# A change to a kernel

A Trainium2 kernel in raw Bass. Each change is traced through the code before it is run; then its result is given, and at the end why.

## The inputs

From the reference program:

~~~python
D_MODEL = 1024
BATCH = 1
SEQ = 256
DEPTH = 2
CHUNK = 64
Q_BLOCK = 128
CONV_WIDTH = 1024
CONV_GROUPS = 16
CONV_K = 3
MLA_HEADS = 16
QK_NOPE = 64
QK_ROPE = 32
V_DIM = 64
Q_LORA = 256
KV_LORA = 128
ROPE_THETA = 10000.0
N_BRANCH = 2
D_FF_DENSE = 2816
N_EXPERTS = 8
TOP_K = 2
D_FF_EXPERT = 1792
N_DENSE = (DEPTH + 1) // 2
N_MOE = DEPTH // 2
EPS = 1e-6
IN_SIZES = (CONV_WIDTH, CONV_WIDTH, CONV_WIDTH, Q_LORA, KV_LORA + QK_ROPE, N_BRANCH * D_MODEL)
IN_COLS = sum(IN_SIZES)
kernel_name = "hybrid_shortconv_mla_moe_trunk"
_drawn_inputs = setup_inputs
def setup_inputs(seed: int = 0) -> dict:
    key = jax.random.key(seed)
    ks = jax.random.split(key, 32)
    def nrm(k, shape, fan_in):
        return jax.random.normal(k, shape, jnp.float32) * (fan_in ** -0.5)
    def gain(k, shape):
        return 1.0 + 0.05 * jax.random.normal(k, shape, jnp.float32)
    x = jax.random.normal(ks[0], (BATCH, SEQ, D_MODEL), jnp.float32)
    offset = jax.random.randint(ks[1], (BATCH,), 0, 64, dtype=jnp.int32) * CHUNK
    positions = offset[:, None] + jnp.arange(SEQ, dtype=jnp.int32)[None, :]
    H = MLA_HEADS
    return {
        "x": x,
        "positions": positions,
        "norm_mix": gain(ks[2], (DEPTH, D_MODEL)),
        "w_in": nrm(ks[3], (DEPTH, D_MODEL, IN_COLS), D_MODEL),
        "b_gate": 0.02 * jax.random.normal(ks[4], (DEPTH, N_BRANCH * D_MODEL), jnp.float32),
        "conv_w": nrm(ks[5], (DEPTH, CONV_K, 1, CONV_WIDTH), CONV_K),
        "w_conv_out": nrm(ks[6], (DEPTH, CONV_WIDTH, D_MODEL), CONV_WIDTH),
        "norm_q": gain(ks[7], (DEPTH, Q_LORA)),
        "norm_kv": gain(ks[8], (DEPTH, KV_LORA)),
        "w_uq": nrm(ks[9], (DEPTH, Q_LORA, H * (QK_NOPE + QK_ROPE)), Q_LORA),
        "w_ukv": nrm(ks[10], (DEPTH, KV_LORA, H * (QK_NOPE + V_DIM)), KV_LORA),
        "w_attn_out": nrm(ks[11], (DEPTH, H * V_DIM, D_MODEL), H * V_DIM),
        "w_mix_out": nrm(ks[12], (DEPTH, D_MODEL, D_MODEL), D_MODEL),
        "norm_ffn": gain(ks[13], (DEPTH, D_MODEL)),
        "dense_w_gate": nrm(ks[14], (N_DENSE, D_MODEL, D_FF_DENSE), D_MODEL),
        "dense_w_up": nrm(ks[15], (N_DENSE, D_MODEL, D_FF_DENSE), D_MODEL),
        "dense_w_down": nrm(ks[16], (N_DENSE, D_FF_DENSE, D_MODEL), D_FF_DENSE),
        "router_w": nrm(ks[17], (N_MOE, D_MODEL, N_EXPERTS), D_MODEL),
        "moe_w_gate": nrm(ks[18], (N_MOE, N_EXPERTS, D_MODEL, D_FF_EXPERT), D_MODEL),
        "moe_w_up": nrm(ks[19], (N_MOE, N_EXPERTS, D_MODEL, D_FF_EXPERT), D_MODEL),
        "moe_w_down": nrm(ks[20], (N_MOE, N_EXPERTS, D_FF_EXPERT, D_MODEL), D_FF_EXPERT),
        "norm_final": gain(ks[21], (D_MODEL,)),
    }
def setup_inputs(seed=0):
    import zlib
    import numpy as np
    out = dict(_drawn_inputs(seed))
    spreads = {}
    factors = {'norm_q': 2.828, 'norm_kv': 3.466}
    for name, (base, spread) in spreads.items():
        noise = np.random.default_rng([zlib.crc32(name.encode()), seed]).standard_normal(out[name].shape)
        drawn = base * np.exp(spread * noise) if base else spread * noise
        out[name] = __import__('jax').numpy.asarray(drawn.astype(out[name].dtype))
    for name, factor in factors.items():
        out[name] = (out[name] * factor).astype(out[name].dtype)
    return out
~~~

## The kernel

This version passes the check below. Parts that the changes do not touch are left out, as marked.

~~~python
from contextlib import ExitStack
import concourse.bass as bass
import numpy as np
from concourse import mybir
F32 = mybir.dt.float32
F32R = mybir.dt.float32r
I32 = mybir.dt.int32
U32 = mybir.dt.uint32
ACT = mybir.ActivationFunctionType
ALU = mybir.AluOpType
AX = mybir.AxisListType.X
ds = bass.ds
P = 128
D = 1024
KC = D // P
S = 256
NT = S // P
DEPTH = 2
CHUNK = 64
CONV_K = 3
HEADS, NOPE, ROPE, VD = 16, 64, 32, 64
# ... lines 22 to 31 left out
NB = 512
# ... lines 33 to 35 left out
G_CHUNKS = ((0, 3), (3, 3), (6, 2))
COL_B, COL_C, COL_U, COL_LAT, COL_G = 0, D, 2 * D, 3 * D, 3 * D + LAT
BLK_LAT, BLK_CU, BLK_B, BLK_GATE0, BLK_UQ, BLK_UKV, BLK_CONV, BLK_GATE, BLK_CONV1, BLK_ATT, BLK_MIX, MIXER = (
# ... lines 39 to 42 left out
SLAB_SIZES = tuple(n * NB for _, n in G_CHUNKS)
# ... lines 44 to 67 left out
HALF = F_EXPERT // 2
HN, HK = HALF // 2, HALF // P
# ... lines 70 to 98 left out
def build_trunk(nc, x, positions, norm_mix, w_in, b_gate, conv_w, w_conv_out, norm_q, norm_kv, w_uq, w_ukv,
# ... lines 100 to 102 left out
    with ctx:
# ... lines 104 to 117 left out
        def sem(name):
            return ctx.enter_context(nc.semaphore(name))
# ... lines 120 to 123 left out
        aT_hi = place("aT_hi", [P, KC, S], F32R)
        aT_lo = place("aT_lo", [P, KC, S], F32R)
        ident = place("ident", [P, P])
# ... lines 127 to 129 left out
        COL_LAT_GAIN, COL_NORM = DEPTH * CONV_K * KC, DEPTH * (CONV_K * KC + LC)
        NCOL = COL_NORM + 2 * DEPTH * KC
        cols = place("cols", [P, NCOL])
# ... lines 133 to 142 left out
        gain0 = small[:, 52:52 + KC]
# ... lines 144 to 155 left out
        (proj, zT, q, k, v, sg_buf, hid_buf, hT_hi_buf, hT_lo_buf, rt, gain, sel, selT, slot_no, token_slot, chosen, tri, ones, tri_r, ones_r, counts, flag, iota_i, ang, turns, rowc, row0, pos_i, posf, freq) = regions(
# ... lines 157 to 166 left out
            [("ang", [P, 4, NT, RH]), ("turns", [P, 4, NT, RH]), ("rowc", [NCOL, P]), ("row0", [KC, P]),
             ("pos_i", [P, NT], I32), ("posf", [P, NT]), ("freq", [P, RH])])
        sg, hid = (b[:, 0:NT * HB].rearrange("p (t n) -> p t n", n=HB) for b in (sg_buf, hid_buf))
        hT_hi, hT_lo = (b[:, 0:HC * S].rearrange("p (c s) -> p c s", s=S) for b in (hT_hi_buf, hT_lo_buf))
# ... lines 171 to 173 left out
        acc = proj[:, 1, :, :].rearrange("p t (c s) -> p (t c) s", s=S)
        hT = mixed[:, :, :].rearrange("p t (c s) -> p (t c) s", s=S)
        bT_hi, bT_lo = place("bT_hi", [P, KC, S], F32R), place("bT_lo", [P, KC, S], F32R)
        p_buf, pT = place("p_buf", [P, 3 * P]), place("pT", [P, 3 * P])
        qkT, s_buf = mixed[:, 0, NB:2 * NB], mixed[:, 1, NB:NB + 3 * P]
        x_hiT, x_loT = (aT_hi, bT_hi), (aT_lo, bT_lo)
        rope_t = mixed[:, 0, :].rearrange("p (n h d) -> p n h d", n=4, h=HEADS)
        assert at[0] <= nc.sbuf_usable_end, at[0] - nc.sbuf_usable_end
# ... lines 182 to 199 stand in the diff
        lat_squared, lat_rstd_made, lat_scaled, lat_tr, lat_hi, lat_lo = (sem(n) for n in (
            "lat_squared", "lat_rstd_made", "lat_scaled", "lat_tr", "lat_hi", "lat_lo"))
        z_made, z_tr, z_in, b_tr, prod_made, prod_hi, prod_lo = (sem(n) for n in (
            "z_made", "z_tr", "z_in", "b_tr", "prod_made", "prod_hi", "prod_lo"))
        heads_ready, kv_act, qk_tr, qk_in, s_made, max_made, p_made, p_tr, p_in, o_made, o_in = (sem(n) for n in (
            "heads_ready", "kv_act", "qk_tr", "qk_in", "s_made", "max_made", "p_made", "p_tr", "p_in", "o_made", "o_in"))
        inv_made, gate_made, m_made = (sem(n) for n in ("inv_made", "gate_made", "m_made"))
        gu_made, silu_made, hid_made, hid_tr, hT_hi_made, hT_lo_made, h_new = (sem(n) for n in (
            "gu_made", "silu_made", "hid_made", "hid_tr", "hT_hi_made", "hT_lo_made", "h_new"))
        xn_hi_made, xn_lo_made, chosen_made, ranks_made, iota_made, flag_made, sel_made, x_hi_tr, x_lo_tr, x_hi_in, x_lo_in, selT_tr, selT_in, y_hi_made, y_lo_made, back_made = (
            sem(n) for n in ("xn_hi_made", "xn_lo_made", "chosen_made", "ranks_made", "iota_made", "flag_made", "sel_made", "x_hi_tr", "x_lo_tr",
                             "x_hi_in", "x_lo_in", "selT_tr", "selT_in", "y_hi_made", "y_lo_made", "back_made"))
        e_raw_in = [sem(f"e_raw_in{s}") for s in range(RAW_SLOTS)]
        e_hi_made, e_lo_made, e_used, e_silu_made, e_hid_made, e_hid_tr, e_hT_hi_made, e_hT_lo_made = (sem(n) for n in (
            "e_hi_made", "e_lo_made", "e_used", "e_silu_made", "e_hid_made", "e_hid_tr", "e_hT_hi_made", "e_hT_lo_made"))
        logits_made, lmax_made, lexp_made, rw_scaled, hT_act, hT_dve, ones_made, angle_made, sines_made = (sem(n) for n in (
            "logits_made", "lmax_made", "lexp_made", "rw_scaled", "hT_act", "hT_dve", "ones_made", "angle_made", "sines_made"))
        down_made, dve_link, pool_link, stored = (sem(n) for n in ("down_made", "dve_link", "pool_link", "stored"))
# ... lines 218 to 221 left out
        OUTS = 1 + PAIRS
        def by_dve(pair, t):
            return pair == PAIR_GATE0 or pair >= PAIR_GATE or (t == 0 and PAIR_UKV <= pair < PAIR_CONV)
        def wait_read(eng, L, pair, t):
            mine = [by_dve(p, t) == by_dve(pair, t) for p in range(PAIRS)]
# ... lines 227 to 234 stand in the diff
            else:
                eng.wait_ge(h_new, (4, 4 + 4 * EXPERTS)[N // 2 - 1])
        def tap_col(L, n, c):
            at_col = (L * CONV_K + n) * KC + c
            return cols[:, at_col:at_col + 1]
        def latent_gain_col(L, c):
            at_col = COL_LAT_GAIN + (2 * L + c if c < 2 else 2 * DEPTH + L)
            return cols[:, at_col:at_col + 1]
        FIRST = [(c, j, c - c0) for j, (c0, n) in enumerate(G_CHUNKS) for c in range(c0, c0 + n)]
        LAST_OF = {c0 + n - 1: j for j, (c0, n) in enumerate(G_CHUNKS)}
        def norm_gain_col(N, c):
            if N == 0:
                return gain0[:, c:c + 1]
            at_col = COL_NORM + (N % 2 * DEPTH + N // 2) * KC + c
            return cols[:, at_col:at_col + 1]
        def wait_out(eng, L, pair, t):
            if pair == PAIR_UKV and t == 1:
                pair, t = pair + 1, 0
            if t == 0:
                eng.wait_ge(out_made, OUTS * L + 1 + pair + 1)
            else:
                b, j = ((BLK_CU + pair, 2) if pair < PAIR_UQ else (BLK_UQ, pair - PAIR_UQ) if pair < PAIR_UKV else
                        (BLK_UKV, pair - PAIR_UKV - 1) if pair < PAIR_CONV else (BLK_CONV + pair - PAIR_CONV, 2))
                eng.wait_ge(used[j], MIX[L] + b + 1)
        def wait_pair_free(eng, L, pair, t):
            if pair >= 2:
                wait_read(eng, L, pair - 2, t)
# ... lines 262 to 268 left out
        def wait_x_read(eng, r, what):
            kind, n, q = what
            if kind == "hidden":
                eng.wait_ge(e_hT_lo_made, 2 * (STEPS * r + n) + q + 1)
            elif kind == "tokens_hi":
                eng.wait_ge(x_hi_in, 4 * (EXPERTS // 2 * r + n) + q + 1)
            elif kind == "tokens_lo":
                eng.wait_ge(x_lo_in, 4 * (EXPERTS // 2 * r + n) + q + 1)
            elif kind == "sel":
                eng.wait_ge(selT_in, EXPERTS // 2 * r + n + 1)
            else:
                eng.wait_ge(h_new, 4 + 4 * (EXPERTS * r + n) + q + 1)
        def second_round(eng, round_of, after=None):
            eng.wait_ge(flag_made, 1)
# ... lines 283 to 289 left out
        def _(sp):
            loaded_reg = sp.alloc_register("loaded")
            def load(b, j, first, parts, settled=False):
# ... lines 293 to 298 left out
                if settled or b >= 2:
                    sp.wait_ge(lo_made[j], b - 1)
                if settled or b >= 1:
                    sp.wait_ge(raw_in[j], loaded)
                for dst, src in parts:
                    sp.dma_start(dst, src).then_inc(raw_in[j], 16)
            def slot(b, j, n, width):
                return raw[:, b % 2, j, 0:n * width].rearrange("p (c n) -> p c n", n=width)
            def slab(b, first, w, col, width=NB):
                for j, (c0, n) in enumerate(G_CHUNKS):
                    load(b, j, first, [(slot(b, j, n, width), w[:, c0:c0 + n, col:col + width])])
# ... lines 310 to 317 left out
                load(b, 2, first, [(slot(b, 2, HC, D), w_down[:, ds(i * HC, HC), :])], True)
            def ffn(F, first, n, w_gate, w_up, w_down):
                gate_up(F, 0, first, w_gate, w_up, True)
                with sp.Fori(1, n) as i:
                    gate_up(F + i, i, first, w_gate, w_up, True)
# ... lines 323 to 335 stand in the diff
                    slab(B + BLK_LAT, B, w_in_c, COL_LAT, LAT)
                for s, col in enumerate((COL_C, COL_C + NB, COL_U, COL_U + NB, COL_B, COL_B + NB)):
                    slab(B + BLK_CU + s, B, w_in_c, col)
                slab(B + BLK_GATE0, B, w_in_c, COL_G)
                for j in range(3):
                    b = B + BLK_UQ
                    load(b, j, B, [(slot(b, j, 2, NB), chunks(w_uq[L])[:, :, j * NB:(j + 1) * NB])])
                for j, (c0, n) in enumerate(((0, 2), (2, 1), (3, 1))):
                    b = B + BLK_UKV
                    load(b, j, B, [(raw[:, b % 2, j, 0:n * NB], w_ukv[L][:, c0 * NB:(c0 + n) * NB])])
                slab(B + BLK_CONV, B, chunks(w_conv_out[L]), 0)
                for g in range(1, 4):
                    slab(B + GATE_BLK[g], B, w_in_c, COL_G + g * NB)
                slab(B + BLK_CONV1, B, chunks(w_conv_out[L]), NB)
# ... lines 350 to 355 left out
                else:
                    def expert_loads(r):
                        for i in range(PER_ROUND * r, PER_ROUND * (r + 1)):
                            _, k, n = GRANULES[i]
                            if RAW_BEFORE[i] is None:
                                s = (i + RAW_SLOTS // 2) % RAW_SLOTS
                                sp.wait_ge(lo_made[s % 6 // 2], MIX[1] + (BLK_MIX, BLK_MIX + 1)[s < RAW_SLOTS // 2] + 1)
                            else:
                                sp.wait_ge(e_lo_made, RAW_BEFORE[i] + 1)
                            if n < GU_N:
                                w, c, col = (moe_w_gate, moe_w_up)[n // KC][0], n % KC, k % 2 * HALF
                                src = w[k // 2, c * P:(c + 1) * P, col:col + HALF]
                            else:
                                row = ((k - 1) % 2 * HK + n - GU_N) * P
                                src = moe_w_down[0][(k - 1) // 2, row:row + P, :]
                            sp.dma_start(raw_of(i), src).then_inc(e_raw_in[i % RAW_SLOTS], 16)
                    expert_loads(0)
                    second_round(sp, expert_loads)
            for t in range(NT):
                sp.wait_ge(xs_made, t + 1)
                sp.dma_start(out[0, t * P:(t + 1) * P, :], xs[:, t, :]).then_inc(stored, 16)
            sp.wait_ge(stored, 16 * NT)
        @block.gpsimd
        def _(pool):
# ... lines 380 to 399 left out
            def norm_root(N):
                pool.wait_ge(sq_act, N + 1)
                pool.wait_ge(sq_dve, N + 1)
                link(pool.tensor_scalar(var, sq_sum, 1.0 / D, EPS, ALU.mult, ALU.add))
                pool.tensor_tensor(rstd[N], var, minus_half[:, 0:2], ALU.pow).then_inc(rstd_made, 1)
# ... lines 405 to 409 left out
            for L in range(DEPTH):
# ... lines 411 to 417 left out
                for n in range(2):
                    pool.tensor_tensor(lat_rstd[:, 2 * n:2 * n + 2], lat_rstd[:, 2 * n:2 * n + 2], rstd[2 * L],
                                       ALU.mult).then_inc(lat_rstd_made, 1)
                pool.wait_ge(o_made, HEADS * (L + 1))
                if L == 1:
                    pool.dma_start(gain[:, :], norm_final.partition_broadcast(P)).then_inc(gain_in, 16)
                    pool.iota(iota_i[:, :], pattern=[[1, S]], base=1, channel_multiplier=0).then_inc(iota_made, 1)
# ... lines 425 to 434 left out
        def _(act):
            def hi(b, j, n, first, settled=False):
                act.wait_ge(raw_in[j], raw_value(b, j, first))
                if settled or b >= 1:
                    reader, value = free_after(b, j) if isinstance(b, int) else (j, b)
                    act.wait_ge(used[reader], value)
                act.activation(w_hi[:, weight_slot(b, j), 0:n], raw[:, b % 2, j, 0:n], ACT.Copy).then_inc(hi_made[j], 1)
            def his(L, b):
                first = MIX[L] if b < MIXER else FFN[L]
                for j in range(3 if b < MIXER else 2):
                    hi(MIX[L] + b, j, mixer_sizes(b)[j], first)
            def square_tile(N):
                wait_residual(act, N)
                act.activation(xs[:, 0, :], h[:, 0, :], ACT.Square, accum_out=sq_sum[:, 0:1]).then_inc(sq_act, 1)
            def transposed_hi(use, dst, banks=range(4)):
                for n in banks:
# ... lines 451 to 461 stand in the diff
                for t in range(NT):
                    wait_out(act, L, pair, t)
                    act.activation(dst(t), bank[2 * (pair % 2) + t][:, :], ACT.Copy,
                                   scale=rstd[2 * L][:, t:t + 1] if pair < PAIR_UQ else 1.0).then_inc(act_out[t], 1)
            def mixer(L):
                B = MIX[L]
# ... lines 468 to 487 stand in the diff
                    for n, (a, b) in enumerate(((0, Q_LORA), (Q_LORA, Q_LORA + KV_LORA))):
                        act.activation(mixed[:, t, a:b], bank[B_LAT + t][:, a:b], ACT.Square, scale=rstd[2 * L][:, t:t + 1],
                                       accum_out=lat_sq[:, 2 * n + t:2 * n + t + 1]).then_inc(lat_squared, 1)
                for t in range(NT):
                    act.activation(mixed[:, t, LAT - ROPE:LAT], bank[B_LAT + t][:, LAT - ROPE:LAT], ACT.Copy,
                                   scale=rstd[2 * L][:, t:t + 1]).then_inc(lat_scaled, 1)
                act.wait_ge(lat_rstd_made, 2 * (L + 1))
                for t in range(NT):
                    for n, (a, b) in enumerate(((0, Q_LORA), (Q_LORA, Q_LORA + KV_LORA))):
                        act.activation(mixed[:, t, a:b], bank[B_LAT + t][:, a:b], ACT.Copy,
                                       scale=lat_rstd[:, 2 * n + t:2 * n + t + 1]).then_inc(lat_scaled, 1)
                for p in range(6):
                    if p < 5:
                        his(L, BLK_CU + p + 1)
# ... lines 502 to 505 left out
                    if p == 1:
                        for c in range(LC):
                            act.wait_ge(lat_tr, 2 * L + (1 if c < 2 else 2))
                            act.activation(lT_hi[:, c, :], bank[B_LT + c // 2][:, c % 2 * S:(c % 2 + 1) * S], ACT.Copy,
                                           scale=latent_gain_col(L, c)).then_inc(lat_hi, 1)
                    if p == 4:
                        for n in range(4):
                            act.wait_ge(z_tr, 4 * L + n + 1)
                            act.activation(zT[:, 2 * n:2 * n + 2, :], bank[B_T + n][:, :].rearrange("p (c s) -> p c s", s=S),
                                           ACT.Copy).then_inc(z_in, 1)
                hi(B + BLK_GATE0, 2, SLAB_SIZES[2], B)
                hi(B + BLK_UQ, 0, UQ_SIZES[0], B)
                for n in range(4):
                    act.wait_ge(prod_made, 4 * L + n + 1)
                    act.activation(bT_hi[:, 2 * n:2 * n + 2, :], acc[:, 2 * n:2 * n + 2, :], ACT.Copy).then_inc(prod_hi, 1)
# ... lines 521 to 526 left out
                for c in range(4):
                    wait_out(act, L, PAIR_UKV + c, 1)
                    src = bank[2 * ((PAIR_UKV + c) % 2) + 1][:, :].rearrange("p (h d) -> p h d", d=NOPE + VD)
                    act.activation(k[:, 1, :].rearrange("p (h d) -> p h d", d=QK)[:, 4 * c:4 * c + 4, 0:NOPE],
                                   src[:, :, 0:NOPE], ACT.Copy).then_inc(kv_act, 1)
                    act.activation(v[:, 1, :].rearrange("p (h d) -> p h d", d=VD)[:, 4 * c:4 * c + 4, :],
                                   src[:, :, NOPE:], ACT.Copy).then_inc(act_out[1], 1)
# ... lines 534 to 540 left out
                for n in range(HEADS + 3):
                    if n < HEADS:
# ... lines 543 to 545 left out
                        act.activation(qkT[0:QK, :], bank[B_QK][0:QK, :], ACT.Copy).then_inc(qk_in, 1)
# ... lines 547 to 555 left out
                    if 2 <= n <= HEADS + 1:
# ... lines 557 to 559 left out
                        act.activation(pT[:, :], bank[B_PT][:, 0:3 * P], ACT.Copy).then_inc(p_in, 1)
# ... lines 561 to 593 left out
            def residual_copies(banks):
                for n in banks:
                    act.wait_ge(tr_made, 28 + n + 1)
                    act.activation(hT[:, 2 * n:2 * n + 2, :], bank[B_T + n][:, :].rearrange("p (c s) -> p c s", s=S),
                                   ACT.Copy).then_inc(hT_act, 1)
# ... lines 599 to 605 left out
            def silu(F, fb):
                for t in range(NT):
                    act.wait_ge((gu_made, used[1])[t], (fb + 1, F + 1)[t])
                    act.activation(sg[:, t, :], bank[B_GU + t][:, 0:HB], ACT.Silu,
                                   scale=rstd[1][:, t:t + 1]).then_inc(silu_made, 1)
# ... lines 611 to 620 left out
            act.dma_start(rowc[0:COL_LAT_GAIN, :], conv_w.rearrange("l k o (c p) -> (l k o c) p", p=P)).then_inc(rows_in, 16)
            r = COL_LAT_GAIN
            for part in (norm_q, norm_kv, norm_mix, norm_ffn):
                n = DEPTH * part.shape[1] // P
                act.dma_start(rowc[r:r + n, :], part.rearrange("l (c p) -> (l c) p", p=P)).then_inc(rows_in, 16)
# ... lines 626 to 645 left out
            for t in range(NT):
                act.activation(xn_hi[:, t, :], h[:, t, :], ACT.Copy, scale=rstd[3][:, t:t + 1]).then_inc(xn_hi_made, 1)
            act.wait_ge(lmax_made, 1)
            for t in range(NT):
                act.activation(rt[:, t, 5, 0:1], rt[:, t, 4, 0:1], ACT.Exp, scale=rstd[3][:, t:t + 1]).then_inc(lexp_made, 1)
            def pair_hi(r, p, q, b):
                act.wait_ge(x_hi_tr, 4 * (EXPERTS // 2 * r + p) + q + 1)
                act.activation(x_hiT[p % 2][:, 2 * q:2 * q + 2, :], bank[b][:, :].rearrange("p (c s) -> p c s", s=S),
                               ACT.Copy).then_inc(x_hi_in, 1)
            def pair_lo(r, p, q, b):
                act.wait_ge(x_lo_tr, 4 * (EXPERTS // 2 * r + p) + q + 1)
                act.activation(x_loT[p % 2][:, 2 * q:2 * q + 2, :], bank[b][:, :].rearrange("p (c s) -> p c s", s=S),
                               ACT.Copy).then_inc(x_lo_in, 1)
            def sel_transposed(r, p, b):
                act.wait_ge(selT_tr, EXPERTS // 2 * r + p + 1)
                act.activation(selT[:, p % 2, :, :], bank[b][:, :].rearrange("p (x s) -> p x s", s=S), ACT.Copy).then_inc(selT_in, 1)
            def expert_silu(r, k):
                act.wait_ge(e_used, SEQ[r, k, KC - 1] + 1)
# ... lines 664 to 667 left out
            def hidden_hi_half(r, k, q, b):
                act.wait_ge(e_hid_tr, 2 * (STEPS * r + k) + q + 1)
                c0, c1 = ((0, 4), (4, HK))[q]
                act.activation(hT_hi_buf[:, c0 * P:c1 * P], bank[b][:, 0:(c1 - c0) * P], ACT.Copy).then_inc(e_hT_hi_made, 1)
            def output_hi(r, e):
                act.wait_ge(e_used, SEQ[r, 2 * e + 2, GU_N + HK - 1] + 1)
                for u in range(2):
                    act.activation(y_hi[:, u * NB:(u + 1) * NB], bank[B_Y[u]][:, :], ACT.Copy).then_inc(y_hi_made, 1)
# ... lines 676 to 707 left out
        def _(dve):
# ... lines 709 to 714 left out
            def lo(b, j, n):
                s = weight_slot(b, j)
                dve.wait_ge(hi_made[j], b + 1)
                dve.tensor_tensor(w_lo[:, s, 0:n], raw[:, b % 2, j, 0:n], w_hi[:, s, 0:n].bitcast(F32),
                                  ALU.subtract).then_inc(lo_made[j], 1)
            def los(L, b):
                for j in range(3 if b < MIXER else 2):
                    lo(MIX[L] + b, j, mixer_sizes(b)[j])
            def square_tile(N):
                wait_residual(dve, N)
                dve.tensor_tensor_reduce(out=xs[:, 1, :], in0=h[:, 1, :], in1=h[:, 1, :], scale=1.0, scalar=0.0,
                                         op0=ALU.mult, op1=ALU.add, accum_out=sq_sum[:, 1:2]).then_inc(sq_dve, 1)
            def scale_tokens(N):
                dve.wait_ge(rstd_made, N + 1)
                dve.wait_ge(gain_in, 16)
                for t in range(NT):
                    dve.scalar_tensor_tensor(out=xs[:, t, :], in0=h[:, t, :], scalar=rstd[N][:, t:t + 1], in1=gain[:, :],
                                             op0=ALU.mult, op1=ALU.mult).then_inc(xs_made, 1)
            def transposed_lo(use, dst, dst_hi, banks=range(4)):
                for n in banks:
# ... lines 735 to 745 stand in the diff
            def heads_of(t, d):
                return t.rearrange("p (h d) -> p h d", d=d)
            def rotary_table():
                dve.wait_ge(pos_in, 16 * NT)
                dve.wait_ge(consts_made, 1)
                link(dve.tensor_copy(posf[:, :], pos_i[:, :]))
                link(*[dve.tensor_scalar(turns[:, 0, t, :], freq[:, :], posf[:, t:t + 1], None, ALU.mult) for t in range(NT)])
# ... lines 753 to 757 left out
                link(dve.tensor_scalar(turns[:, 1], turns[:, 0], 1.0 / two_pi, magic, ALU.mult, ALU.add))
                link(dve.tensor_scalar(turns[:, 2], turns[:, 1], magic, None, ALU.subtract))
                for part in (part1, part2, part3):
                    link(dve.scalar_tensor_tensor(out=turns[:, 0], in0=turns[:, 2], scalar=-part, in1=turns[:, 0],
                                                  op0=ALU.mult, op1=ALU.add))
                link(dve.tensor_scalar(ang[:, 0], turns[:, 0], 3.1415925, -3.1415925, ALU.min, ALU.max))
                dve.tensor_scalar(ang[:, 1], ang[:, 0], 0.5, None, ALU.mult).then_inc(angle_made, 1)
                dve.wait_ge(sines_made, 1)
                dve.tensor_copy(sin[:, :, :], ang[:, 2])
                link(dve.tensor_tensor(turns[:, 3], ang[:, 3], ang[:, 3], ALU.mult))
# ... lines 768 to 774 stand in the diff
                dve.tensor_tensor(part, part, bank[2 * t + u][:, :], ALU.add).then_inc(h_new, 1)
            def mixer(L):
                B = MIX[L]
                def add_bias(g):
                    for t in range(NT):
                        wait_out(dve, L, GATE_PAIR[g], t)
                        part = gates[:, t, g * NB:(g + 1) * NB]
                        dve.scalar_tensor_tensor(out=part, in0=bank[2 * (GATE_PAIR[g] % 2) + t][:, :], scalar=rstd[2 * L][:, t:t + 1],
# ... lines 783 to 794 stand in the diff
                                in_row += 1
                                dve.wait_ge(first_hi, in_row)
# ... lines 797 to 813 stand in the diff
                link(dve.tensor_tensor(kt[0], k1, cos[:, :, :], ALU.mult), dve.tensor_tensor(kt[1], k2, sin[:, :, :], ALU.mult),
                     dve.tensor_tensor(kt[2], k1, sin[:, :, :], ALU.mult), dve.tensor_tensor(kt[3], k2, cos[:, :, :], ALU.mult))
                link(dve.tensor_tensor(k_rope[:, :, 0:RH], kt[0], kt[1], ALU.subtract),
                     dve.tensor_tensor(k_rope[:, :, RH:], kt[2], kt[3], ALU.add))
                for p in range(6):
                    if p < 5:
                        los(L, BLK_CU + p + 1)
                    if p == 1:
                        for c in range(LC):
                            dve.wait_ge(lat_hi, LC * L + (2 if c < 2 else 3))
                            dve.scalar_tensor_tensor(out=lT_lo[:, c, :], in0=bank[B_LT + c // 2][:, c % 2 * S:(c % 2 + 1) * S],
                                                     scalar=latent_gain_col(L, c),
                                                     in1=lT_hi[:, c, :].bitcast(F32), op0=ALU.mult,
                                                     op1=ALU.subtract).then_inc(lat_lo, 1)
                    if p == 3:
                        for t in range(NT):
                            wait_read(dve, L, PAIR_B - 1, t)
                            dve.tensor_tensor(proj[:, 0, t, :], proj[:, 0, t, :], proj[:, 1, t, :], ALU.mult).then_inc(z_made, 1)
# ... lines 832 to 843 left out
                for n in range(4):
                    part = acc[:, 2 * n:2 * n + 2, :]
                    dve.wait_ge(b_tr, 4 * L + n + 1)
                    dve.tensor_tensor(part, part, bank[B_T + n][:, :].rearrange("p (c s) -> p c s", s=S), ALU.mult).then_inc(prod_made, 1)
                for n in range(4):
                    part = acc[:, 2 * n:2 * n + 2, :]
                    dve.wait_ge(prod_hi, 4 * L + n + 1)
                    dve.tensor_tensor(bT_lo[:, 2 * n:2 * n + 2, :], part, bT_hi[:, 2 * n:2 * n + 2, :].bitcast(F32),
                                      ALU.subtract).then_inc(prod_lo, 1)
# ... lines 853 to 858 left out
                for c in range(4):
                    wait_out(dve, L, PAIR_UKV + c, 0)
                    src = heads_of(bank[2 * ((PAIR_UKV + c) % 2)][:, :], NOPE + VD)
                    link(dve.tensor_copy(heads_of(k[:, 0, :], QK)[:, 4 * c:4 * c + 4, 0:NOPE], src[:, :, 0:NOPE]))
                    dve.tensor_copy(heads_of(v[:, 0, :], VD)[:, 4 * c:4 * c + 4, :], src[:, :, NOPE:]).then_inc(dve_out[0], 1)
# ... lines 864 to 867 left out
                for t in range(NT):
# ... lines 869 to 878 left out
                    dve.tensor_tensor(q1, r[0], r[1], ALU.subtract).then_inc(heads_ready, 1)
                    dve.tensor_tensor(q2, r[2], r[3], ALU.add).then_inc(heads_ready, 1)
                los(L, BLK_GATE)
                for n in range(HEADS + 3):
# ... lines 883 to 895 left out
                    if n >= 3:
                        dve.wait_ge(o_made, HEADS * L + n - 2)
                        dve.wait_ge(inv_made, HEADS * L + n - 2)
                        for t in range(NT):
                            dve.tensor_scalar(xs[:, t, (n - 3) * VD:(n - 2) * VD], bank[B_O][:, t * VD:(t + 1) * VD],
                                              row_inv[(n - 1) % 2][:, t:t + 1], None, ALU.mult).then_inc(o_in, 1)
# ... lines 902 to 917 left out
                for t in range(NT):
                    wait_out(dve, L, PAIR_CONV1, t)
                    dve.tensor_tensor(mixed[:, t, NB:D], gates[:, t, NB:D], bank[2 * (PAIR_CONV1 % 2) + t][:, :],
                                      ALU.mult).then_inc(dve_out[t], 1)
# ... lines 922 to 937 left out
                def add_mixed(u):
                    for t in range(NT):
                        wait_out(dve, L, PAIR_MIX + u, t)
                        part = h[:, t, u * NB:(u + 1) * NB]
# ... lines 942 to 1022 left out
            def split_tokens(t):
                dve.wait_ge(xn_hi_made, t + 1)
                dve.scalar_tensor_tensor(out=xn_lo[:, t, :], in0=h[:, t, :], scalar=rstd[3][:, t:t + 1],
                                         in1=xn_hi[:, t, :].bitcast(F32), op0=ALU.mult, op1=ALU.subtract).then_inc(xn_lo_made, 1)
# ... lines 1027 to 1049 left out
            def output_lo(E):
                for u in range(2):
                    dve.wait_ge(y_hi_made, 2 * E + u + 1)
                    dve.tensor_tensor(y_lo[:, u * NB:(u + 1) * NB], bank[B_Y[u]][:, :], y_hi[:, u * NB:(u + 1) * NB].bitcast(F32),
                                      ALU.subtract).then_inc(y_lo_made, 1)
            def add_output(E, e, q, b):
                dve.wait_ge(back_made, 4 * E + q + 1)
                part = h[:, q // 2, q % 2 * NB:(q % 2 + 1) * NB]
                dve.scalar_tensor_tensor(out=part, in0=bank[b][:, :], scalar=expert_gate[:, q // 2, e:e + 1],
                                         in1=part, op0=ALU.mult, op1=ALU.add).then_inc(h_new, 1)
            def expert_hidden(r, k):
                for u in range(2):
                    part = slice(u * HN, (u + 1) * HN)
                    dve.wait_ge(e_silu_made, 2 * (STEPS * r + k) + u + 1)
                    dve.tensor_tensor(hid_buf[:, part], sg_buf[:, part], bank[B_UP[u]][:, 0:HN], ALU.mult).then_inc(e_hid_made, 1)
            def hidden_lo_half(r, k, q, b):
                dve.wait_ge(e_hT_hi_made, 2 * (STEPS * r + k) + q + 1)
                c0, c1 = ((0, 4), (4, HK))[q]
                dve.tensor_tensor(hT_lo_buf[:, c0 * P:c1 * P], bank[b][:, 0:(c1 - c0) * P],
                                  hT_hi_buf[:, c0 * P:c1 * P].bitcast(F32), ALU.subtract).then_inc(e_hT_lo_made, 1)
            def experts(r):
# ... lines 1071 to 1074 left out
                for q, b in enumerate(B_XLO):
                    dve.wait_ge(x_lo_tr, 4 * (EXPERTS // 2 * r) + q + 1)
                    dve.tensor_copy(x_loT[0][:, 2 * q:2 * q + 2, :], bank[b][:, :].rearrange("p (c s) -> p c s", s=S)).then_inc(x_lo_in, 1)
# ... lines 1078 to 1113 left out
        def _(pe):
# ... lines 1115 to 1122 left out
            def slab(L, b, pair, x_hi, x_lo, use=None, after_granule_0=None):
                for j, (c0, nc_) in enumerate(G_CHUNKS):
                    pe.wait_ge(lo_made[j], MIX[L] + b + 1)
                    by_chunk = use is not None and j < 2
                    order = [(c, t) for c in range(nc_) for t in range(NT)] if by_chunk else [
                        (c, t) for t in range(NT) for c in range(nc_)]
                    for c, t in order:
                        if use is not None and t == 0:
                            pe.wait_ge(tr_lo, 4 * use + (c0 + c) // 2 + 1)
                        if j == 0 and c == 0:
                            wait_pair_free(pe, L, pair, t)
                        last = product(bank[2 * (pair % 2) + t][:, :], tile(x_hi, c0 + c, t), tile(x_lo, c0 + c, t),
                                       w(L, j, c, NB, NB, w_hi), w(L, j, c, NB, NB, w_lo), c0 + c == 0, c0 + c == KC - 1)
                        if j == 2 and t == 0 and c == nc_ - 1:
                            last.then_inc(out_made, 1)
# ... lines 1138 to 1163 stand in the diff
                        wait_read(pe, L, PAIR_MIX + u, t)
                    transpose_tokens(lambda t: h[:, t, :], tr_made, (u,))
# ... lines 1166 to 1176 stand in the diff
                    for c in range(nc_):
                        if L == 0 and c0 + c in LAST_OF:
# ... lines 1179 to 1192 stand in the diff
                            if c0 + c == KC - 1 and t == 0:
                                last.then_inc(out_made, 1)
                    last.then_inc(used[j], 1)
                for p in range(6):
                    if p == 5:
# ... lines 1198 to 1201 left out
                    if L == 0 and p == 1:
                        pe.wait_ge(cols_made, 1)
                    slab(L, BLK_CU + p, PAIR_CU + p, aT_hi, aT_lo)
# ... lines 1205 to 1298 left out
                def half(src, u, sem_ready, value):
# ... lines 1300 to 1336 left out
            def down_tile(t, u, start, stop, x_hi=hT_hi, x_lo=hT_lo, s=2):
                for c in range(HC):
                    part = slice(c * D + u * NB, c * D + (u + 1) * NB)
                    last = product(bank[2 * t + u][:, :], tile(x_hi, c, t), tile(x_lo, c, t), w_hi[:, s, part], w_lo[:, s, part],
                                   start and c == 0, stop and c == HC - 1)
                return last
            def last_down(F, fb):
                last_tile = (False, True, hT_last_hi, hT_last_lo, weight_slot(F, 2))
                pe.wait_ge(hT_lo_made, fb + 1)
                pe.wait_ge(lo_made[2], F + 1)
                for t in range(NT):
                    last = down_tile(t, 0, *last_tile)
# ... lines 1349 to 1355 stand in the diff
                hidden_transposes(fb - 1)
                gate_up(F, fb, 1)
                down(F - 1, fb - 1, start)
            pe.wait_ge(ident_made, 1)
            mixer(0)
            F = FFN[0]
            for j in range(2):
                pe.wait_ge(tr_lo, 12 + 2 * j + 2)
# ... lines 1364 to 1410 left out
            def bring_back(r, e, q, b):
# ... lines 1412 to 1416 left out
                pe.matmul(bank[b][:, :], tokens, y_lo[:, u * NB:(u + 1) * NB], start=False, stop=True).then_inc(back_made, 1)
# ... lines 1418 to 1422 left out
            def gate_up_granule(r, k, n):
# ... lines 1424 to 1434 left out
                for u in range(2):
                    part = slice(u * HN, (u + 1) * HN)
# ... lines 1437 to 1439 left out
            def down_granule(r, k, n):
# ... lines 1441 to 1446 left out
                part = slice(c * P, (c + 1) * P)
# ... lines 1448 to 1513 left out
~~~

## The check

Each version is built for the chip and then run in the instruction-level simulator with its race detector on. The run must end, and the outputs must be finite and agree with the reference within bounds. A version can fail by a data race, a semaphore race, a deadlock, NaN or inf, wrong values, a read of memory that it has not written, or a refusal by the build. The simulator fills memory that was never written with NaN and refuses most reads of bytes that still belong to an earlier tile.

## Change 1, to the kernel above

~~~diff
--- before.py
+++ after.py
@@ -182,18 +182,20 @@
         bank = [ctx.enter_context(nc.psum_tensor(f"bank{i}", [P, NB], F32)) for i in range(8)]
         B_QK, B_S, B_PT, B_O = 4, 5, 6, 7
         B_T = 4
+        T_FIRST, T_MIXER1 = (0, 1, 2, 3, 6, 7, 0, 1), (6, 7, 6, 7)
         B_LAT, B_LT = 4, 6
         raw_in = [sem(f"raw_in{j}") for j in range(3)]
         hi_made = [sem(f"hi_made{j}") for j in range(3)]
         lo_made = [sem(f"lo_made{j}") for j in range(3)]
         used = [sem(f"used{j}") for j in range(3)]
-        h_in = [sem(f"h_in{t}") for t in range(NT)]
+        h_in = [sem(f"h_in{u}") for u in range(2)]
         rows_in, gain_in, bias_in, router_in, pos_in = (sem(n) for n in (
             "rows_in", "gain_in", "bias_in", "router_in", "pos_in"))
         ident_made, consts_made, cols_tr, cols_made = (sem(n) for n in ("ident_made", "consts_made", "cols_tr", "cols_made"))
         row0_in, gain0_tr, gain0_made, first_hi, first_lo = (sem(n) for n in (
             "row0_in", "gain0_tr", "gain0_made", "first_hi", "first_lo"))
         first_in = [sem(f"first_in{c}") for c in range(KC)]
+        first_tr, first_aT_hi, first_aT_lo = (sem(n) for n in ("first_tr", "first_aT_hi", "first_aT_lo"))
         sq_act, sq_dve, rstd_made, xs_made = (sem(n) for n in ("sq_act", "sq_dve", "rstd_made", "xs_made"))
         tr_made, tr_hi, tr_lo = (sem(n) for n in ("tr_made", "tr_hi", "tr_lo"))
         out_made, act_out, dve_out = sem("out_made"), [sem("act_out0"), sem("act_out1")], [sem("dve_out0"), sem("dve_out1")]
@@ -227,8 +229,8 @@
             eng.wait_ge((dve_out if by_dve(pair, t) else act_out)[t], sum(mine) * L + sum(mine[:pair + 1]))
         def wait_residual(eng, N):
             if N == 0:
-                for t in range(NT):
-                    eng.wait_ge(h_in[t], 16)
+                for u in range(2):
+                    eng.wait_ge(h_in[u], 16)
             elif N % 2:
                 for t in range(NT):
                     wait_read(eng, N // 2, PAIRS - 1, t)
@@ -323,13 +325,17 @@
                     down(F + i - 1, i - 1, first, w_down)
                 down(F + n - 1, n - 1, first, w_down)
             sp.dma_start(row0[:, :], norm_mix[0].rearrange("(c p) -> c p", p=P)).then_inc(row0_in, 16)
-            for t in range(NT):
-                sp.dma_start(h[:, t, :], x[0, t * P:(t + 1) * P, :]).then_inc(h_in[t], 16)
+            def input_half(u):
+                part = slice(u * NB, (u + 1) * NB)
+                sp.dma_start(h[:, :, part], x[0].rearrange("(t p) d -> p t d", p=P)[:, :, part]).then_inc(h_in[u], 16)
+            input_half(0)
             for L in range(DEPTH):
                 B = MIX[L]
                 w_in_c = chunks(w_in[L])
                 if L == 0:
                     for c, j, at_c in FIRST:
+                        if c == 2:
+                            input_half(1)
                         sp.dma_start(raw[:, 0, j, at_c * LAT:(at_c + 1) * LAT], w_in_c[:, c, COL_LAT:COL_LAT + LAT]).then_inc(
                             raw_in[LAST_OF[c]] if c in LAST_OF else first_in[c], 16)
                 else:
@@ -451,11 +457,11 @@
                     act.wait_ge(tr_made, 4 * use + n + 1)
                     act.activation(dst[:, 2 * n:2 * n + 2, :], bank[B_T + n][:, :].rearrange("p (c s) -> p c s", s=S),
                                    ACT.Copy).then_inc(tr_hi, 1)
-            def residual_hi(N, use, halves=(), banks=()):
-                for n in banks or (n for u in halves for n in (2 * u, 2 * u + 1)):
+            def residual_hi(N, use, halves, at_bank=(4, 5, 6, 7)):
+                for n in (n for u in halves for n in (2 * u, 2 * u + 1)):
                     act.wait_ge(tr_made, 4 * use + n + 1)
                     for x in range(2):
-                        last = act.activation(aT_hi[:, 2 * n + x, :], bank[B_T + n][:, x * S:(x + 1) * S], ACT.Copy,
+                        last = act.activation(aT_hi[:, 2 * n + x, :], bank[at_bank[n]][:, x * S:(x + 1) * S], ACT.Copy,
                                               scale=norm_gain_col(N, 2 * n + x))
                     last.then_inc(tr_hi, 1)
             def out_copy(L, pair, dst):
@@ -468,20 +474,25 @@
                 if L == 0:
                     act.wait_ge(gain0_made, 1)
                     for n in range(4):
-                        residual_hi(0, 0, banks=(n,))
                         for c, j, at_c in FIRST[2 * n:2 * n + 2]:
+                            act.wait_ge(tr_made if c % 2 else first_tr, n + 1)
+                            act.activation(aT_hi[:, c, :], bank[T_FIRST[c]][:, 0:S], ACT.Copy,
+                                           scale=norm_gain_col(0, c)).then_inc(tr_hi if c % 2 else first_aT_hi, 1)
                             act.wait_ge(raw_in[LAST_OF[c]] if c in LAST_OF else first_in[c], 16)
                             act.activation(w_hi[:, j, at_c * LAT:(at_c + 1) * LAT], raw[:, 0, j, at_c * LAT:(at_c + 1) * LAT],
                                            ACT.Copy).then_inc(hi_made[LAST_OF[c]] if c in LAST_OF else first_hi, 1)
+                    hi(B + BLK_CU, 0, SLAB_SIZES[0], B)
                     square_tile(0)
+                    for j in (1, 2):
+                        hi(B + BLK_CU, j, SLAB_SIZES[j], B)
                     act.wait_ge(angle_made, 1)
                     act.activation(ang[:, 2:4, :, :], ang[:, 0:2, :, :], ACT.Sin).then_inc(sines_made, 1)
                 else:
-                    residual_hi(2, 4, (0,))
+                    residual_hi(2, 4, (0,), T_MIXER1)
                     hi(B, 2, LAT_SIZES[2], B)
-                    residual_hi(2, 4, (1,))
+                    residual_hi(2, 4, (1,), T_MIXER1)
                     square_tile(2)
-                his(L, BLK_CU)
+                    his(L, BLK_CU)
                 act.wait_ge(rstd_made, 2 * L + 1)
                 for t in range(NT):
                     act.wait_ge((out_made, used[2])[t], (OUTS * L + 1, MIX[L] + BLK_LAT + 1)[t])
@@ -735,11 +746,11 @@
                     dve.wait_ge(tr_hi, 4 * use + n + 1)
                     dve.tensor_tensor(dst[:, 2 * n:2 * n + 2, :], bank[B_T + n][:, :].rearrange("p (c s) -> p c s", s=S),
                                       dst_hi[:, 2 * n:2 * n + 2, :].bitcast(F32), ALU.subtract).then_inc(tr_lo, 1)
-            def residual_lo(N, use, halves=(), banks=()):
-                for n in banks or (n for u in halves for n in (2 * u, 2 * u + 1)):
+            def residual_lo(N, use, halves, at_bank=(4, 5, 6, 7)):
+                for n in (n for u in halves for n in (2 * u, 2 * u + 1)):
                     dve.wait_ge(tr_hi, 4 * use + n + 1)
                     for x in range(2):
-                        last = dve.scalar_tensor_tensor(out=aT_lo[:, 2 * n + x, :], in0=bank[B_T + n][:, x * S:(x + 1) * S],
+                        last = dve.scalar_tensor_tensor(out=aT_lo[:, 2 * n + x, :], in0=bank[at_bank[n]][:, x * S:(x + 1) * S],
                                                         scalar=norm_gain_col(N, 2 * n + x),
                                                         in1=aT_hi[:, 2 * n + x, :].bitcast(F32), op0=ALU.mult, op1=ALU.subtract)
                     last.then_inc(tr_lo, 1)
@@ -768,7 +779,7 @@
                 link(dve.tensor_scalar(cos[:, :, :], turns[:, 3], -2.0, 1.0, ALU.mult, ALU.add))
             def channel_constants():
                 dve.wait_ge(cols_tr, 1)
-                dve.tensor_copy(cols[:, :], bank[2][:, 0:NCOL]).then_inc(cols_made, 1)
+                dve.tensor_copy(cols[:, :], bank[3][:, 0:NCOL]).then_inc(cols_made, 1)
             def add_down(t, u):
                 dve.wait_ge((down_made, used[2])[u], (1, FFN[0] + DENSE)[u])
                 part = h[:, t, u * NB:(u + 1) * NB]
@@ -783,12 +794,15 @@
                                                  in1=part, op0=ALU.mult, op1=ALU.add).then_inc(dve_out[t], 1)
                 if L == 0:
                     dve.wait_ge(gain0_tr, 1)
-                    dve.tensor_copy(gain0, bank[0][:, 0:KC]).then_inc(gain0_made, 1)
+                    dve.tensor_copy(gain0, bank[7][:, 0:KC]).then_inc(gain0_made, 1)
                     dve.wait_ge(gain0_made, 1)
                     in_row = 0
                     for n in range(4):
-                        residual_lo(0, 0, banks=(n,))
                         for c, j, at_c in FIRST[2 * n:2 * n + 2]:
+                            dve.wait_ge(tr_hi if c % 2 else first_aT_hi, n + 1)
+                            dve.scalar_tensor_tensor(out=aT_lo[:, c, :], in0=bank[T_FIRST[c]][:, 0:S],
+                                                     scalar=norm_gain_col(0, c), in1=aT_hi[:, c, :].bitcast(F32),
+                                                     op0=ALU.mult, op1=ALU.subtract).then_inc(tr_lo if c % 2 else first_aT_lo, 1)
                             if c in LAST_OF:
                                 dve.wait_ge(hi_made[j], 1)
                             else:
@@ -797,17 +811,20 @@
                             part = slice(at_c * LAT, (at_c + 1) * LAT)
                             dve.tensor_tensor(w_lo[:, j, part], raw[:, 0, j, part], w_hi[:, j, part].bitcast(F32),
                                               ALU.subtract).then_inc(lo_made[j] if c in LAST_OF else first_lo, 1)
+                    lo(B + BLK_CU, 0, SLAB_SIZES[0])
                     square_tile(0)
+                    lo(B + BLK_CU, 1, SLAB_SIZES[1])
                     channel_constants()
                     rotary_table()
+                    lo(B + BLK_CU, 2, SLAB_SIZES[2])
                 else:
-                    residual_lo(2, 4, (0,))
+                    residual_lo(2, 4, (0,), T_MIXER1)
                     for t in range(NT):
                         add_down(t, 1)
                     lo(B, 2, LAT_SIZES[2])
-                    residual_lo(2, 4, (1,))
+                    residual_lo(2, 4, (1,), T_MIXER1)
                     square_tile(2)
-                los(L, BLK_CU)
+                    los(L, BLK_CU)
                 dve.wait_ge(lat_scaled, 6 * L + 2)
                 k1, k2 = mixed[:, :, LAT - ROPE:LAT - RH], mixed[:, :, LAT - RH:LAT]
                 kt = [rope_k[:, n, :, :] for n in range(4)]
@@ -1138,26 +1155,23 @@
                     last.then_inc(used[j], 1)
                     if j == 0 and after_granule_0 is not None:
                         after_granule_0()
-            def transpose_tokens(src, use, halves=(0, 1)):
+            def transpose_tokens(src, use, halves=(0, 1), at_bank=(4, 5, 6, 7)):
                 for u in halves:
                     for n in (2 * u, 2 * u + 1):
                         for c in (2 * n, 2 * n + 1):
                             for t in range(NT):
-                                last = pe.transpose(bank[B_T + n][:, (c % 2) * S + t * P:(c % 2) * S + (t + 1) * P],
+                                last = pe.transpose(bank[at_bank[n]][:, (c % 2) * S + t * P:(c % 2) * S + (t + 1) * P],
                                                     src(t)[:, c * P:(c + 1) * P], ident[:, :])
                         last.then_inc(use, 1)
             def keep_busy(b, n):
                 for _ in range(n):
                     pe.transpose(bank[b][:, 0:P], ident[:, :], ident[:, :])
-            def transpose_input():
-                for t in range(NT):
-                    pe.wait_ge(h_in[t], 16)
-                    for n in range(4):
-                        for c in (2 * n, 2 * n + 1):
-                            last = pe.transpose(bank[B_T + n][:, (c % 2) * S + t * P:(c % 2) * S + (t + 1) * P],
-                                                h[:, t, c * P:(c + 1) * P], ident[:, :])
-                        if t == NT - 1:
-                            last.then_inc(tr_made, 1)
+            def transpose_input(u):
+                pe.wait_ge(h_in[u], 16)
+                for c in range(4 * u, 4 * u + 4):
+                    for t in range(NT):
+                        last = pe.transpose(bank[T_FIRST[c]][:, t * P:(t + 1) * P], h[:, t, c * P:(c + 1) * P], ident[:, :])
+                    last.then_inc(tr_made if c % 2 else first_tr, 1)
             def residual_half(L, u):
                 def transposes():
                     for t in range(NT):
@@ -1166,11 +1180,11 @@
                 return transposes
             def mixer(L):
                 if L == 0:
-                    keep_busy(3, 8)
+                    keep_busy(B_LAT + 1, 8)
                     pe.wait_ge(row0_in, 16)
-                    pe.transpose(bank[0][:, 0:KC], row0[:, :], ident[0:KC, 0:KC]).then_inc(gain0_tr, 1)
-                    transpose_input()
-                    keep_busy(3, 6)
+                    pe.transpose(bank[7][:, 0:KC], row0[:, :], ident[0:KC, 0:KC]).then_inc(gain0_tr, 1)
+                    transpose_input(0)
+                    keep_busy(B_LAT + 1, 8)
                 for j, (c0, nc_) in enumerate(G_CHUNKS):
                     if L:
                         pe.wait_ge(lo_made[j], MIX[L] + BLK_LAT + 1)
@@ -1179,14 +1193,19 @@
                             pe.wait_ge(lo_made[j], 1)
                         elif L == 0:
                             pe.wait_ge(first_lo, c0 + c + 1 - j)
-                        if L == 0 and c0 + c == 3:
+                        if L == 0 and c0 + c == 2:
+                            pe.wait_ge(gain0_made, 1)
+                            transpose_input(1)
+                        if L == 0 and c0 + c == 4:
                             pe.wait_ge(rows_in, 16 * 5)
-                            pe.transpose(bank[2][:, 0:NCOL], rowc[:, :], ident[0:NCOL, 0:NCOL]).then_inc(cols_tr, 1)
+                            pe.transpose(bank[3][:, 0:NCOL], rowc[:, :], ident[0:NCOL, 0:NCOL]).then_inc(cols_tr, 1)
                         if L and c0 + c == 2:
                             pe.wait_ge(h_new, 4)
-                            transpose_tokens(lambda t: h[:, t, :], tr_made, (1,))
-                        for n in ((0, 1) if c0 + c == 0 else ((c0 + c) // 2,)):
-                            pe.wait_ge(tr_lo, 16 * L + n + 1)
+                            transpose_tokens(lambda t: h[:, t, :], tr_made, (1,), T_MIXER1)
+                        if L == 0 and (c0 + c) % 2 == 0:
+                            pe.wait_ge(first_aT_lo, (c0 + c) // 2 + 1)
+                        else:
+                            pe.wait_ge(tr_lo, 16 * L + (c0 + c) // 2 + 1)
                         for t in range(NT):
                             last = product(bank[B_LAT + t][:, 0:LAT], tile(aT_hi, c0 + c, t), tile(aT_lo, c0 + c, t),
                                            w(L, j, c, LAT, LAT, w_hi), w(L, j, c, LAT, LAT, w_lo), c0 + c == 0, c0 + c == KC - 1)
@@ -1349,7 +1368,7 @@
                 last.then_inc(down_made, 1)
                 down_tile(0, 1, *last_tile)
                 pe.wait_ge(h_new, 2)
-                transpose_tokens(lambda t: h[:, t, :], tr_made, (0,))
+                transpose_tokens(lambda t: h[:, t, :], tr_made, (0,), T_MIXER1)
                 down_tile(1, 1, *last_tile).then_inc(used[2], 1)
             def ffn_step(F, fb, start):
                 gate_up(F, fb, 0)
~~~

### Trace

1. The diff, hunk by hunk.
- Constants `T_FIRST = (0,1,2,3,6,7,0,1)` and `T_MIXER1 = (6,7,6,7)`; `h_in` now counts column halves; new semaphores `first_tr`, `first_aT_hi`, `first_aT_lo`.
- `wait_residual`: waits both `h_in[u]`.
- SP: `x` is loaded as two halves `h[:, :, u*512:(u+1)*512]`, half 1 issued before weight chunk 2.
- ACT `residual_hi`, DVE `residual_lo`: bank taken from `at_bank`.
- ACT mixer 0: one copy per chunk out of `bank[T_FIRST[c]]`; the `BLK_CU` `hi` calls are split around `square_tile(0)`.
- `cols` is read from bank 3, `gain0` from bank 7.
- DVE mixer 0: one `aT_lo` per chunk; `lo` calls interleaved.
- PE: `transpose_input(u)`, `keep_busy` on bank 5, gain transpose into bank 7, `cols` transpose into bank 3 at chunk 4, new waits, layer 1 transposes into banks 6, 7.

2. The loads. `x[0].rearrange("(t p) d -> p t d")` sliced to 512 columns is [128, 2, 512], with 2 KiB runs; the SBUF side steps partitions in dim 0 only. Each half has its own semaphore and one increment of 16. `transpose_input(0)` reads columns 0 to 511 after `h_in[0]`, and `transpose_input(1)` reads 512 to 1023 after `h_in[1]`. Both squares wait for both halves.

3. Counts in layer 0. Even chunks 0, 2, 4, 6 raise `first_tr`, `first_aT_hi`, `first_aT_lo` to 1, 2, 3, 4; odd chunks raise `tr_made`, `tr_hi`, `tr_lo` to 1, 2, 3, 4. For c = 0 the waits are 1, for c = 5 `n + 1` = 3, for c = 7 it is 4. PE waits `first_aT_lo >= c//2 + 1` or `tr_lo >= c//2 + 1`. The `tr_*` totals after use 0 remain 4, so `16 * L` and `28 + n + 1` still fit. Each semaphore has one incrementing engine. The ACT read of a bank precedes the DVE read through `tr_hi` or `first_aT_hi`.

4. Banks reused by `transpose_input(1)`, issued at c = 2: chunks 4 to 7 go to banks 6, 7, 0, 1. Are banks 0 and 1 read out? Before the products of c = 0 PE waited `first_aT_lo >= 1`, raised by DVE's read of bank 0; before c = 1 it waited `tr_lo >= 1`, DVE's read of bank 1. Bank 7 held the gain transpose, and `pe.wait_ge(gain0_made, 1)` stands directly before the call. Bank 6 has no earlier printed use.

5. `cols` into bank 3 at c = 4. Bank 3 held chunk 3, and PE waited `tr_lo >= 2` at c = 3, the second odd chunk's DVE read. Closed. The next writer of bank 3 is the slab of pair `p == 1` (banks 2, 3 for an odd pair), preceded by `pe.wait_ge(cols_made, 1)`; the value of `PAIR_CU` is left out. Before the change `cols` sat in bank 2 under this wait, and banks 2 and 3 belong to one pair, so the parity is the same. Banks 0 and 1 are rewritten by the first slab after the waits at c = 6 and 7.

6. Latent products now start at c = 0 into banks 4 and 5 after a single wait, the former wait on n = 0 and 1 being removed. Before these products in layer 0 bank 4 holds no transposes any more, and bank 5 only `keep_busy` output, written by PE alone. The Trainium skill's "PSUM — Partial Sum Buffer" states that matmuls start and complete in program order, and that a first-matmul flag clears bits only in its own bank; transposes into banks 6, 7, 0, 1, 3 leave the groups in 4 and 5 intact.

7. Can layer 0 hang? ACT chunk 4 needs `first_tr >= 3` from `transpose_input(1)`, which needs `first_lo` for chunk 2's position: `pe.wait_ge(first_lo, 3)` or `lo_made[0]`. Chunk 2 is in `LAST_OF`, so the wait is `lo_made[0] >= 1`, raised in DVE's c = 2 step, which needs only transposes of half 0. `hi(BLK_CU, 0)` waits on `used` of the latent block, which PE raises without the squares. DVE's `lo(BLK_CU, 1)` needs ACT's `hi` j = 1, which needs no later DVE work; ACT waits `angle_made` only after `hi` j = 2; DVE's `rotary_table` raises it, waits `sines_made`, then does `lo` j = 2. No cycle. `free_after` is left out.

8. Layer 1, first half. `last_down` calls `transpose_tokens(..., (0,), T_MIXER1)`: n = 0 into bank 6, n = 1 into bank 7, `tr_made` 17 and 18. Before the change these went to banks 4 and 5. The earlier users of banks 6 and 7 in the dense FFN (the hidden transposes among them) are left out. The printed waits before it are `hT_lo_made >= fb + 1`, which covers the last hidden transposes' readers, and `h_new >= 2`.

9. Layer 1, second half, at c = 2: n = 2 goes to `T_MIXER1[2]` = 6 and n = 3 to `T_MIXER1[3]` = 7, both reused. What has PE waited for? At c = 0: `tr_lo >= 16 + 0 + 1` = 17; at c = 1: 17 again. 17 is DVE's read of n = 0, bank 6. DVE's read of n = 1, bank 7, raises 18, and PE waits for 18 only after the transposes, at c = 2. Is bank 7 overwritten under its readers?

10. The line before the transposes is `pe.wait_ge(h_new, 4)`. DVE's order is `residual_lo(2, 4, (0,), T_MIXER1)`, then `add_down(t, 1)` for t = 0, 1, which raise `h_new` to 3 and 4. `h_new >= 4` fires on completion of a DVE instruction queued after both reads of bank 7, and those reads stood behind `tr_hi >= 18`, ACT's completion on bank 7. The same skill page gives the Vector queue as strict FIFO, and "VectorE: DVE Perf Modes" says the next op does not start until the pipe has emptied. That page warns that this does not make a same-engine read-after-write safe; here the earlier access is a read, consumed before the later add completes. So `h_new >= 4` closes banks 6 and 7.

11. Layer 1 products at c = 0 write banks 4 and 5 after `tr_lo >= 17`. These banks no longer hold residual transposes. Their last FFN readers are in left-out lines; PE passed `hT_lo_made` for the last step in `last_down`. The reads at `residual_hi(2, 4, (1,))` wait `tr_made` 19, 20, and PE waits `tr_lo` 19 at c = 4, 5 and 20 at c = 6, 7. `add_down` reads banks 1 and 3, apart from 6 and 7.

12. Operands: ACT and DVE read fp32 PSUM `[128, 256]` with one PSUM input each; `gain0` is written before both `gain0_made` waits. Three semaphores are added; the total with left-out lines cannot be formed, the printed ones number near 105 of the 256 on the core, of which some are reserved.

13. Weighing. No printed line gives a certain fault. The riskiest new access is the second-half transpose into bank 7 in layer 1, closed by `pe.wait_ge(h_new, 4)` through DVE's queue order rather than by a wait on the reader's own semaphore. Next comes the first-half write to banks 6 and 7, whose earlier readers are not printed. The forecast is a pass, with a data race as the likeliest alternative.

Verdict before the run: it passes the check (chance of passing: 77 in 100).

### Result

The version passed the check. It also gave the right result on a Trainium2 chip.

## Why change 1 passed

A near version failed with a data race:

~~~text
PsumBankConflict: PSUM bank conflict (core 0): DVE READ(bank0) and the earlier Activation READ(bank0) both use PSUM bank 0, partitions 0-31, and nothing orders them: the earlier instruction is Activation instruction #9 and engine DVE is only synchronized with Activation instructions through #7.
Prior Instruction I-2149 : ACT Activation out=[dt.float32r@aT_hi_53_set+256:[[2048, 128], [1, 256]]] in=[dt.float32@bank0_set+256:[[512, 128], [1, 256]], 0, dt.float32@small_64_set+53:[[64, 128], [1, 1]], 0] func=ActivationFunctionType.Copy  update:S[tr_hi]++1
[cut]
~~~

From that version to this one (the hunks that bear on the fault; 4 others are left out):

~~~diff
--- before.py
+++ after.py
@@ -183,5 +183,5 @@
         B_QK, B_S, B_PT, B_O = 4, 5, 6, 7
         B_T = 4
-        T_FIRST, T_MIXER1 = (0, 1, 2, 3), (6, 7, 6, 7)
+        T_FIRST, T_MIXER1 = (0, 1, 2, 3, 6, 7, 0, 1), (6, 7, 6, 7)
         B_LAT, B_LT = 4, 6
         raw_in = [sem(f"raw_in{j}") for j in range(3)]
@@ -476,7 +476,6 @@
                     for n in range(4):
                         for c, j, at_c in FIRST[2 * n:2 * n + 2]:
-                            if c % 2 == 0:
-                                act.wait_ge(tr_made, n + 1)
-                            act.activation(aT_hi[:, c, :], bank[T_FIRST[n]][:, c % 2 * S:(c % 2 + 1) * S], ACT.Copy,
+                            act.wait_ge(tr_made if c % 2 else first_tr, n + 1)
+                            act.activation(aT_hi[:, c, :], bank[T_FIRST[c]][:, 0:S], ACT.Copy,
                                            scale=norm_gain_col(0, c)).then_inc(tr_hi if c % 2 else first_aT_hi, 1)
                             act.wait_ge(raw_in[LAST_OF[c]] if c in LAST_OF else first_in[c], 16)
@@ -802,5 +801,5 @@
                         for c, j, at_c in FIRST[2 * n:2 * n + 2]:
                             dve.wait_ge(tr_hi if c % 2 else first_aT_hi, n + 1)
-                            dve.scalar_tensor_tensor(out=aT_lo[:, c, :], in0=bank[T_FIRST[n]][:, c % 2 * S:(c % 2 + 1) * S],
+                            dve.scalar_tensor_tensor(out=aT_lo[:, c, :], in0=bank[T_FIRST[c]][:, 0:S],
                                                      scalar=norm_gain_col(0, c), in1=aT_hi[:, c, :].bitcast(F32),
                                                      op0=ALU.mult, op1=ALU.subtract).then_inc(tr_lo if c % 2 else first_aT_lo, 1)
@@ -1170,5 +1169,8 @@
             def transpose_input(u):
                 pe.wait_ge(h_in[u], 16)
-                transpose_tokens(lambda t: h[:, t, :], tr_made, (u,), T_FIRST)
+                for c in range(4 * u, 4 * u + 4):
+                    for t in range(NT):
+                        last = pe.transpose(bank[T_FIRST[c]][:, t * P:(t + 1) * P], h[:, t, c * P:(c + 1) * P], ident[:, :])
+                    last.then_inc(tr_made if c % 2 else first_tr, 1)
             def residual_half(L, u):
                 def transposes():
@@ -1193,13 +1195,12 @@
                             pe.wait_ge(first_lo, c0 + c + 1 - j)
                         if L == 0 and c0 + c == 2:
+                            pe.wait_ge(gain0_made, 1)
                             transpose_input(1)
                         if L == 0 and c0 + c == 4:
                             pe.wait_ge(rows_in, 16 * 5)
-                            pe.transpose(bank[7][:, 0:NCOL], rowc[:, :], ident[0:NCOL, 0:NCOL]).then_inc(cols_tr, 1)
+                            pe.transpose(bank[3][:, 0:NCOL], rowc[:, :], ident[0:NCOL, 0:NCOL]).then_inc(cols_tr, 1)
                         if L and c0 + c == 2:
                             pe.wait_ge(h_new, 4)
                             transpose_tokens(lambda t: h[:, t, :], tr_made, (1,), T_MIXER1)
-                        if L == 0 and c0 + c == 1:
-                            pe.wait_ge(gain0_made, 1)
                         if L == 0 and (c0 + c) % 2 == 0:
                             pe.wait_ge(first_aT_lo, (c0 + c) // 2 + 1)
~~~

The easiest place to break is the layer-0 copy-out, now split per chunk: ACT writes `aT_hi[:, c, :]`, then DVE writes `aT_lo[:, c, :]`, both reading PSUM. The rule comes from the Trainium skill's "PSUM — Partial Sum Buffer": two engines on one bank × quadrant collide, read against read and at disjoint columns included. The message applies the same rule.

The near version kept chunks 2n and 2n+1 in `bank[T_FIRST[n]]`. DVE's read of chunk 0 waited only `first_aT_hi >= 1`, while ACT went on to chunk 1 in the same bank. That is the message's prior instruction: `bank0_set+256`, updating `tr_hi`. The DVE read is likely chunk 0's; its lines are cut. The original `residual_hi` was safe because `last.then_inc(tr_hi, 1)` followed both reads of a bank.

Here `T_FIRST = (0, 1, 2, 3, 6, 7, 0, 1)` with `bank[T_FIRST[c]][:, 0:S]` leaves one chunk per bank at a time, so `dve.wait_ge(tr_hi if c % 2 else first_aT_hi, n + 1)` covers ACT's sole read of that content. Chunks 6 and 7 reuse banks 0 and 1 in `transpose_input(1)`, after PE passed `first_aT_lo >= 1` and `tr_lo >= 1`; chunk 5 enters bank 7 after `pe.wait_ge(gain0_made, 1)`. ACT's later reads follow those transposes through `first_tr` and `tr_made`.

The trace in hindsight. Steps 3 and 4 decided it: ACT before DVE per bank, and reuse of banks 0, 1, 7 closed. Step 3 never noted that this order needs one chunk per bank; step 13 ranked layer 1's bank 7 riskiest instead.

Step 7's "waits on `used` of the latent block" and "needs no later DVE work" rest on `free_after`, which is left out, so the printed code does not show them. Step 12's "near 105" is too low: the printed semaphores recount to 122 plus `RAW_SLOTS`. Step 8's list of printed waits omits `pe.wait_ge(lo_made[2], F + 1)`. Step 10 omits the exception that stands beside the pipe rule it cites: a next op that is not held starts earlier. Steps 5, 8 and 11 rested on left-out lines. The pass settles those doubts and step 10's queue-order argument for the checker.

To carry over. When an ACT-then-DVE copy-out of PSUM is split into finer steps with a semaphore per step, check that the wait before each DVE read covers every ACT read of that bank and quadrant that is not ordered after the DVE read, not just of the same columns. Then check each bank that the new layout reuses against its last reader.
